# A change to a kernel

A Trainium2 kernel in Tile. Each change is traced through the code before it is run; then its result is given, and at the end why.

## The inputs

From the reference program:

~~~python
D_MODEL = 1024
BATCH = 1
SEQ = 512
DEPTH = 1
N_META = 16
EPS = 1e-6
D_FF = 2816
MLA_HEADS = 8
MLA_Q_RANK = 256
MLA_KV_RANK = 128
MLA_NOPE = 64
MLA_ROPE = 32
MLA_V = 64
ROPE_THETA = 10000.0
Q_BLOCK = 128
GDN_HEADS = 8
GDN_DK = 64
GDN_DV = 64
CONV_K = 4
CHUNK = 64
SPLITS = (MLA_Q_RANK, MLA_KV_RANK, MLA_ROPE,
          GDN_HEADS * GDN_DK, GDN_HEADS * GDN_DK, GDN_HEADS * GDN_DV,
          GDN_HEADS, GDN_HEADS, GDN_HEADS * GDN_DV,
          D_MODEL, D_MODEL)
D_IN = sum(SPLITS)
GDN_CONV_CH = 2 * GDN_HEADS * GDN_DK + GDN_HEADS * GDN_DV
HEAD_DIM = 64
D_MIX = D_MODEL
A_HEADS = D_MIX // 2 // HEAD_DIM
A_KV = A_HEADS // 4
B_HEADS = D_MIX // 2 // HEAD_DIM
B_KV = B_HEADS // 4
D_A = A_HEADS * HEAD_DIM
D_B = B_HEADS * HEAD_DIM
KV_A = A_KV * HEAD_DIM
KV_B = B_KV * HEAD_DIM
N_HEADS_TOTAL = A_HEADS + B_HEADS
SWA_WINDOW = 128
ATTN_BLOCK = 128
CMP_LEN = 32
CMP_STRIDE = 16
CMP_HIDDEN = 256
SEL_LEN = 64
SEL_TOPK = 16
NSA_WINDOW = 512
NSA_Q_CHUNK = 32
def setup_inputs(seed=0):
    out = dict(first_inputs(seed))
    for name, value in second_inputs(seed + 1).items():
        if name != "x":
            out[name + "_2"] = value
    return out
def setup_inputs(seed=0):
    import zlib
    import numpy as np
    out = dict(_drawn_inputs(seed))
    spreads = {}
    factors = {'ffn1_norm': 5.821,
     'mix_norm': 4.563,
     'q_norm': 8.0,
     'kv_norm': 8.0,
     'gdn_norm': 7.908,
     'ffn2_norm': 7.483,
     'final_norm': 2.902,
     'b_ada_2': 8.0,
     'norm_gain_2': 5.818,
     'b_nsa_gate_2': 8.0,
     'q_gain_a_2': 8.0,
     'k_gain_a_2': 8.0,
     'sinks_2': 49.783,
     'q_gain_b_2': 8.0,
     'k_gain_cmp_2': 8.0,
     'k_gain_sel_2': 8.0,
     'k_gain_win_2': 8.0,
     'cmp_pos_k_2': 8.0,
     'cmp_pos_v_2': 3.282,
     'w_cmp_k1_2': 5.766,
     'w_cmp_k2_2': 5.322,
     'rel_bias_2': 4.322}
    for name, (base, spread) in spreads.items():
        noise = np.random.default_rng([zlib.crc32(name.encode()), seed]).standard_normal(out[name].shape)
        drawn = base * np.exp(spread * noise) if base else spread * noise
        out[name] = __import__('jax').numpy.asarray(drawn.astype(out[name].dtype))
    for name, factor in factors.items():
        out[name] = (out[name] * factor).astype(out[name].dtype)
    return out
~~~

## The kernel

This version passes the check below. Parts that the changes do not touch are left out, as marked.

~~~python
import math
from contextlib import ExitStack
from itertools import chain
import numpy as np
import concourse.bass as bass
import concourse.tile as tile
from concourse import mybir
F32 = mybir.dt.float32
F32R = mybir.dt.float32r
U8 = mybir.dt.uint8
AF = mybir.ActivationFunctionType
ALU = mybir.AluOpType
# ... lines 13 to 15 left out
NM = 16
S = 512
NT = S + NM
D = 1024
KD = 8
FF = 2816
KF = FF // 128
HF = KF // 2
EPS = 1e-6
BIG = 1e30
# ... lines 26 to 28 left out
FULL = [(0, 512)]
# ... lines 30 to 36 left out
def _vec(v):
    return np.ascontiguousarray(v.reshape(-1, 128).T)
class Pack:
    def __init__(self):
        self.parts, self.at, self.n = [], {}, 0
    def add(self, name, a):
        a = np.asarray(a, np.float32).reshape(128, -1)
        self.at[name] = (self.n, a.shape[1])
        self.parts.append(a)
        self.n += a.shape[1]
# ... lines 47 to 53 left out
def shape_constants():
# ... lines 55 to 77 left out
    cmp_ = np.zeros((128, 4, 32), np.float32)
# ... lines 79 to 105 left out
def prep(inp):
# ... lines 107 to 118 left out
    seg["ba"] = np.concatenate([seg["b"], seg["a"], np.zeros((D, 48), w.dtype), kr, kr[:, 16:], kr[:, :16]], 1)
    blocks = []
    for n in WIN_ORDER:
        key = n.rstrip("0123456789")
        j = int(n[len(key):] or 0)
        blocks.append(seg[key][:, 128 * j:128 * j + 128].reshape(KD, 128, 128).transpose(1, 0, 2))
    a["win"] = np.ascontiguousarray(np.stack(blocks))
    wq = f("w_uq")[0].reshape(256, 8, 96)
    wq = np.concatenate([wq, wq[:, :, 80:], wq[:, :, 64:80]], 2).reshape(2, 128, 1024)
    wk = f("w_ukv")[0].reshape(128, 8, 128)
    a["wml"] = np.ascontiguousarray(np.stack([np.concatenate([wq[0, :, 256 * p:256 * p + 256], wq[1, :, 256 * p:256 * p + 256],
                                                              wk[:, 2 * p, :64], wk[:, 2 * p + 1, :64]], 1) for p in range(4)]))
    a["wmv"] = np.ascontiguousarray(wk[:, :, 64:].reshape(128, 512))
# ... lines 132 to 138 stand in the diff
    seg = {n: w[:, o[i]:o[i + 1]] for i, n in enumerate(names)}
    a["w2t"] = np.ascontiguousarray(np.concatenate([seg[n] for n in ["qa", "ka", "va", "ks", "vs", "qb", "kw", "vw", "gb"]], 1)
# ... lines 141 to 148 stand in the diff
    for n in ("ffn1_norm", "mix_norm", "q_norm", "kv_norm", "ffn2_norm"):
        v.add(n, _vec(f(n)[0]))
    v.add("final_norm", _vec(f("final_norm")))
# ... lines 152 to 158 stand in the diff
        v.add(n, np.concatenate([f(n)[0], f(n)[0]]))
    for n in "kv":
        v.add("pos" + n, f(f"cmp_pos_{n}_2")[0].reshape(16, 2, 64).transpose(1, 2, 0))
# ... lines 162 to 164 left out
    for i, c in enumerate(packs):
# ... lines 166 to 169 left out
def weave(main, side=(), rate=1.0, fill=(), fill_rate=0.0):
    side, due, fdue = iter(side), 0.0, 0.0
    for _ in main:
        due, fdue = due + rate, fdue + fill_rate
        while due >= 1:
            next(side, None)
            due -= 1
        while fdue >= 1:
            next(fill, None)
            fdue -= 1
    for _ in side:
        fdue += fill_rate
        while fdue >= 1:
            next(fill, None)
            fdue -= 1
def body(tc, A, out, VAT, CAT, tap=lambda name, ap: None):
    nc = tc.nc
    V, SC, G, T, SY = nc.vector, nc.scalar, nc.gpsimd, nc.tensor, nc.sync
    es = ExitStack()
    def pool(name, bufs=1, side="left", st=es, **k):
        return st.enter_context(tc.tile_pool(name=name, bufs=bufs, side=side, **k))
    def scope():
        st = ExitStack()
        es.callback(st.close)
        return st
# ... lines 195 to 197 left out
    wp = pool("weights")
    big = pool("big")
    sm = pool("small", 3)
# ... lines 201 to 205 left out
    C = lambda n: col(cst, CAT, n)
    W = lambda n, j=None: col(vec, VAT, n, j)
    ident, ones = C("ident"), C("ones")
    hst = scope()
    hp = pool("h", st=hst)
    hT = hp.tile([128, KD, NT], F32, name="hT")
    SY.dma_start(out=vec, in_=A["vec"])
    turn = {}
    ALL = "01234567"
    def bank(group=ALL):
        i = turn.get(group, 0)
        turn[group] = i + 1
        b = group[i % len(group)]
        return psum.tile([128, 512], F32, tag="b" + b, name="b" + b)
    feed, fed = [], []
    HW = 640
    def split_weights(src, shape):
        n = int(np.prod(shape[1:]))
        raw = wp.tile([128, 1024], F32, tag="wraw", name="wraw", bufs=RAWS)
        def view(t, dims):
            t = t[:, :int(np.prod(dims))]
            return t.rearrange("p (a b) -> p a b", a=dims[0]) if len(dims) == 2 else t
        SY.dma_start(out=view(raw, shape[1:]), in_=src)
        pieces = [(0, shape[1:])]
        if len(shape) == 3 and shape[1] > 1:
            h = (shape[1] + 1) // 2
# ... lines 232 to 242 stand in the diff
                opened.append(split_weights(*feed.pop(0)))
            piece = next(opened[0], None)
            if piece is None:
                opened.pop()
                continue
            hi, lo, raw, w, views = piece
            SC.activation(hi[:, :w], raw, AF.Copy)
# ... lines 250 to 256 stand in the diff
            n = min(step, K - o)
            feed.append((src[:, o:o + n], (128, n, 128)))
    def split_x(hi, lo, src, scale=None):
        if scale is None:
            SC.activation(hi, src, AF.Copy)
            V.tensor_sub(lo, src, hi.bitcast(F32))
        else:
            SC.activation(hi, src, AF.Copy, scale=scale)
            V.scalar_tensor_tensor(lo, src, scale, hi.bitcast(F32), op0=ALU.mult, op1=ALU.subtract)
    def mm3(ps, wh, wl, xh, xl, start, stop):
        T.matmul(ps, lhsT=wh, rhs=xh, start=start, stop=False)
        T.matmul(ps, lhsT=wh, rhs=xl, start=False, stop=False)
        T.matmul(ps, lhsT=wl, rhs=xh, start=False, stop=stop)
    def parts(hi, lo, cols):
        return [(hi[:, :, o:o + w], lo[:, :, o:o + w]) for o, w in cols]
    def mm_steps(banks, K, xs):
        one = len(banks) > 1 and banks[0].tensor is banks[1].tensor
        k = 0
        while k < K:
            wh, wl = next_w()
# ... lines 277 to 286 left out
    def mm_block(*args):
        for _ in mm_steps(*args):
            pass
    def rpow(dst, src):
        G.tensor_tensor(out=dst, in0=src, in1=C("mhalf")[0:src.shape[0], 0:src.shape[1]], op=ALU.pow)
    def token_rsqrt(acc, blocks, nfeat, name, grp=ALL):
# ... lines 293 to 304 left out
    def rows(dst, r, meta, grp=ALL):
        dg = sm.tile([128, 4, 128], F32, tag="diag", name="diag", bufs=1)
        V.tensor_tensor(out=dg, in0=ident.unsqueeze(1).to_broadcast([128, 4, 128]),
                        in1=r[:, 0:4].unsqueeze(2).to_broadcast([128, 4, 128]), op=ALU.mult)
        p = bank(grp)
        T.matmul(p, lhsT=ones, rhs=dg.rearrange("p a b -> p (a b)"), start=True, stop=True)
        o = NM if meta else 0
        SC.activation(dst[:, o:o + S], p, AF.Copy)
        if meta:
            d2 = sm.tile([NM, NM], F32, tag="diag2", name="diag2", bufs=1)
            V.tensor_scalar(d2, ident[:NM, :NM], r[:NM, 4:5], None, op0=ALU.mult)
            p2 = bank(grp)
            T.matmul(p2[:, :NM], lhsT=ones[:NM, :], rhs=d2, start=True, stop=True)
            SC.activation(dst[:, 0:NM], p2[:, :NM], AF.Copy)
    def add_square(acc, src, first, tp):
        if first:
            SC.activation(acc, src, AF.Square)
        else:
# ... lines 323 to 340 stand in the diff
            gh = gp.tile([128, HF, n_tok], F32R, name="gh")
            gl = gp.tile([128, HF, n_tok], F32R, name="gl")
            turn[ALL] = 0
            for hf in range(2):
                late = None
                for m in range(HF):
                    pg = [bank() for _ in halves]
                    mm_block(pg, KD, xs)
                    if late:
                        next(sc, None)
                        late()
                    pu = [bank() for _ in halves]
                    mm_block(pu, KD, xs)
                    def gated(m=m, pg=pg, pu=pu):
                        g = tp.tile([128, n_tok], F32, tag="g", name="g")
                        u = tp.tile([128, n_tok], F32, tag="u", name="u")
                        t = tp.tile([128, n_tok], F32, tag="t", name="t")
                        for b, (o, w) in zip(pg, halves):
                            V.tensor_mul(g[:, o:o + w], b[:, :w], R[:, o:o + w])
                        SC.activation(t, g, AF.Tanh, scale=0.5)
                        for b, (o, w) in zip(pu, halves):
                            V.tensor_mul(u[:, o:o + w], b[:, :w], R[:, o:o + w])
                        V.scalar_tensor_tensor(g, t, 1.0, g, op0=ALU.add, op1=ALU.mult)
                        V.tensor_mul(u, u, g)
                        split_x(gh[:, m], gl[:, m], u)
                    if hf == m == 0:
                        sc, late = scales(), gated
                        next(sc)
                    else:
# ... lines 370 to 383 stand in the diff
    X = [None, None]
    for i in (1, 0):
        xp = pool(f"xg{i}", side="right", st=(xst, xbst)[i])
        X[i] = tuple(xp.tile([128, KD, HALVES[i][1]], F32R, name=f"x{c}{i}") for c in "hl")
# ... lines 388 to 393 stand in the diff
    for k0, n in ((0, 1), (1, 1), (2, 2), (4, 2), (6, 2)):
        SY.dma_start(out=hT[:, k0:k0 + n], in_=A["xT"][:, k0:k0 + n])
        if k0 in (0, 2):
            prefetch(1 + k0 // 2)
        for k in range(k0, k0 + n):
            split_all(k, "ffn1_norm")
    SY.dma_start(out=cst, in_=A["cst0"])
    def scales1():
        for k in range(KD):
            add_square(accq, hT[:, k], k == 0, sm)
# ... lines 404 to 410 stand in the diff
    for m in range(KD):
        split_all(m, "mix_norm")
        SY.dma_start(out=hD[:, m], in_=hT[:, m, NM:])
    tap("h1", hT)
    if tap("stop1", None):
        return es.close()
    hst.close()
    bD = dram.tile([16, 384], F32, name="bD")
    def distances(tp):
        c5 = tp.tile([128, 768], F32, name="c5", bufs=1)
        SY.dma_start(out=c5[:16], in_=A["cst3"][:16, 768:])
        oh = tp.tile([32, 768], F32, name="oh", bufs=1)
        SY.dma_start(out=oh, in_=A["cst3"][:32, 0:768])
        rel = tp.tile([32, 16], F32, name="rel", bufs=1)
        SY.dma_start(out=rel, in_=A["rel"])
# ... lines 426 to 429 left out
            V.tensor_add(c5[:16, a * 384:a * 384 + 384], p[:16, 0:384], c5[:16, a * 384:a * 384 + 384])
            yield
        for a in range(2):
            SY.dma_start(out=bD[8 * a:8 * a + 8], in_=c5[8 * a:8 * a + 8, a * 384:a * 384 + 384])
    feed.append((A["wmv"], (128, 512)))
    for hp in range(4):
        feed.append((A["wml"][hp], (128, 640)))
    for w in ("wgo", "wmo"):
        for m in range(KD):
            feed_block(A[w][m], 4)
    for m in range(KD):
        feed_block(A["wo"][m], KD)
    feed_ffn("2")
    gst, mst, s2st, ost = scope(), scope(), scope(), scope()
    kp = pool("mixed", st=gst)
# ... lines 445 to 448 left out
    qh = kp.tile([128, 2, S], F32R, name="qh")
    ql = kp.tile([128, 2, S], F32R, name="ql")
    ch = kp.tile([128, NT], F32R, name="ch")
    cl = kp.tile([128, NT], F32R, name="cl")
# ... lines 453 to 461 left out
    XF = [(X[0][0][:, :, NM:], X[0][1][:, :, NM:]), X[1]]
    HF_ = [(0, 256), (256, 256)]
    def win(name, banks, tp, cin=None, half=None):
# ... lines 465 to 467 left out
        xs = X if every else XF if half is None else [XF[half]]
        if every or half is not None:
            pp = [bank(banks) for _ in xs]
        else:
            p = bank(banks)
            pp = [p[:, o:o + w] for o, w in HF_]
        yield from mm_steps(pp, KD, xs)
        yield True
        def scaled(dst, r=slice(0, 128)):
# ... lines 477 to 488 left out
            t = tp.tile([128, NT], F32, tag="ct", name="ct")
# ... lines 490 to 498 left out
        elif key == "z":
            zr = tp.tile([128, S], F32, tag="gr", name="zr")
            scaled(zr)
            t = tp.tile([128, S], F32, tag="gt", name="zt")
            SC.activation(t, zr, AF.Tanh, scale=0.5)
# ... lines 504 to 509 stand in the diff
            SC.activation(gr, gr, AF.Tanh, scale=0.5)
            SY.dma_start(out=thD[:, j + (8 if key == "gg" else 0), o:o + w], in_=gr)
    N_FIRST = 13
    RATE0, RATE1, RATE2, RATE3 = 0.8, 0.7, 1.5, 2.0
    with ExitStack() as st:
        tp = pool("conv_t", 2, side="right", st=st)
        cins = [tp.tile([128, NT + 3], F32, name=f"cin{i}", bufs=1) for i in range(3)]
# ... lines 517 to 540 left out
    hb = lambda ap, n=64: ap.unsqueeze(2).to_broadcast([ap.shape[0], ap.shape[1], n])
    v3 = lambda ap, n: ap.rearrange("p (a b) -> p a b", a=n)
    bk = {"side": "4567", "tree": ("2", "3")}
    def latent():
        grp = bk["side"]
        aq = sm.tile([128, NT], F32, tag="sq", name="aq", bufs=2)
        SC.activation(aq[:, :S], cq[:, 0], AF.Square)
        aq2 = sm.tile([128, NT], F32, tag="sq", name="aq2", bufs=2)
# ... lines 549 to 552 left out
        akv = sm.tile([128, NT], F32, tag="sq", name="akv", bufs=2)
# ... lines 554 to 579 left out
    SY.dma_start(out=cg, in_=A["cst1"])
# ... lines 581 to 604 left out
        V.tensor_scalar(beta, beta, 0.5, 0.5, op0=ALU.mult, op1=ALU.add)
        V.tensor_tensor(out=sa, in0=pv[:, :, 8:16], in1=bc4(W("dt_bias"), 5), op=ALU.add)
        yield
        SC.activation(e1, sa, AF.Abs)
        SC.activation(e1, e1, AF.Exp, scale=-1.0)
        V.tensor_scalar(e2, e1, 2.0, None, op0=ALU.add)
# ... lines 611 to 618 left out
        V.tensor_scalar(sa, sa, 0.0, None, op0=ALU.max)
        V.scalar_tensor_tensor(sa, se, 2.0, sa, op0=ALU.mult, op1=ALU.add)
# ... lines 621 to 634 left out
        gl = ge[:, 64:96].rearrange("p (b j r) -> p b j r", b=4, r=2)
# ... lines 636 to 640 left out
        V.tensor_scalar(hbeta, beta, 0.5, None, op0=ALU.mult)
# ... lines 642 to 645 left out
    def tl(nm, bufs=1, meta=False):
# ... lines 647 to 661 left out
        sq = tl("sqt")
# ... lines 663 to 692 left out
        todo = [("kT", kn, 2), ("nkT", nkb, 1)]
# ... lines 694 to 700 left out
        for nm, src, bufs in todo:
# ... lines 702 to 709 left out
    def tree_inputs(b, d, qs=(0, 1)):
# ... lines 711 to 753 left out
    def tree(b, d):
# ... lines 755 to 759 left out
        for lv in range(1, levels):
            last = lv == levels - 1
# ... lines 762 to 798 left out
    def scan(b, d):
# ... lines 800 to 836 left out
        sq = tl("sqt")
# ... lines 838 to 852 left out
        V.tensor_tensor(out=v3(ot, 8), in0=v3(ot, 8), in1=hb(rs[:, 0:8]), op=ALU.mult)
        yield
        p = bank(bk["side"])
        for j in range(4):
            T.transpose(p[:, j * 128:j * 128 + 128], ot[:, j * 128:j * 128 + 128], ident)
        V.tensor_tensor(out=og[:, :, b * 128:b * 128 + 128], in0=v3(p, 4), in1=zs[:, :, b * 128:b * 128 + 128], op=ALU.mult)
        yield
    D_ = {b: {} for b in (4, 0, 1, 2, 3)}
    side = chain(rates(), chunk_inputs(4, D_[4]), latent(), tree_inputs(4, D_[4]), tree(4, D_[4]), scan(4, D_[4]), chunk_inputs(0, D_[0]))
# ... lines 862 to 867 stand in the diff
        return es.close()
    bk.update(side="456", tree=("01", "23"))
    with ExitStack() as st:
        pools[True] = pool("gdn_b", 1, side="right", st=st)
        fill = gates(1, pools[True], "7")
        weave(tree_inputs(0, D_[0], (0,)), tree_inputs(0, D_[0], (1,)), 1.0, fill, RATE1)
        for b in range(4):
            side = [scan(b - 1, D_[b - 1])] if b else []
# ... lines 876 to 879 left out
        for _ in fill:
# ... lines 881 to 887 left out
    QB, SB, TB, OB = "01", "234", "56", "7"
# ... lines 889 to 893 left out
    SY.dma_start(out=causal, in_=A["cst2"][:, NT:])
    NK = 4
    Kh = [tq.tile([128, NT], F32R, name=f"Kh{i}", bufs=1) for i in range(NK)]
    Kl = [tq.tile([128, NT], F32R, name=f"Kl{i}", bufs=1) for i in range(NK)]
    split_x(Kh[0][64:128], Kl[0][64:128], krope[64:128])
    for i in range(1, NK):
        for t in (Kh, Kl):
            G.tensor_scalar(t[i][64:128], t[0][64:128].bitcast(F32), 1.0, 0.0, op0=ALU.mult, op1=ALU.add)
    wvh, wvl = next_w()
    for j, (o, n) in enumerate(XB + [MB]):
        p = bank(ALL)
        mm3(p[:n], ch[:, o:o + n], cl[:, o:o + n], wvh, wvl, True, True)
        (V.tensor_copy if j % 2 else SC.copy)(Vt[:n, j], p[:n])
    wm, Q = [None], {}
    def project(h):
        par = h % 2
        if par == 0:
            wm[0] = next_w()
        wh, wl = wm[0]
        p = bank(QB)
        for k in range(2):
            c = slice(256 * k + 128 * par, 256 * k + 128 * par + 128)
            mm3(p, wh[:, c], wl[:, c], qh[:, k], ql[:, k], k == 0, k == 1)
        q = tq.tile([128, S], F32, tag="q", name="q")
        V.scalar_tensor_tensor(q, p, -(96.0 ** -0.5), tabk[:, NM:], op0=ALU.mult, op1=ALU.mult)
        Q[h] = tq.tile([128, S], F32R, tag="Qh", name="Qh"), tq.tile([128, S], F32R, tag="Ql", name="Ql")
        split_x(*Q[h], q)
        if par == 0:
            for o, w in [(0, 264), (264, 264)]:
                p = bank(QB)
                mm3(p[:, :w], wh[:, 512:640], wl[:, 512:640], ch[:, o:o + w], cl[:, o:o + w], True, True)
                for a in range(2):
                    i = (h + a) % NK
                    split_x(Kh[i][0:64, o:o + w], Kl[i][0:64, o:o + w], p[64 * a:64 * a + 64, :w])
    def scores(hp, d):
        d["pn"] = []
        for h in (2 * hp, 2 * hp + 1):
            i3 = h % NK
            Qh, Ql = Q.pop(h)
            pn = mp.tile([128, 4, NT], F32, tag="pn", name="pn", bufs=4)
            d["pn"].append(pn)
            for i in (3, 2, 1, 0):
                nk = NM + 128 * (i + 1)
                parts = [(0, nk)] if nk <= 512 else [(0, 264), (264, 264)]
# ... lines 938 to 945 left out
                last = len(parts) - 1
# ... lines 947 to 953 left out
    def outputs(hp, d):
# ... lines 955 to 958 left out
        for par in range(2):
            pm = bank(TB)
# ... lines 961 to 1003 left out
    for hp in range(1, 4):
# ... lines 1005 to 1022 left out
    wst.close()
    tap("om", om)
    if tap("stop4", None):
        return es.close()
    x2st, h2st = scope(), scope()
    x2p = pool("xg2", side="right", st=x2st)
    xh = x2p.tile([128, KD, S], F32R, name="xh2")
# ... lines 1030 to 1035 stand in the diff
        mh, ml = tp.tile([128, KD, S], F32R, name="mh"), tp.tile([128, KD, S], F32R, name="ml")
        for j in range(4):
            split_x(omh[:, j], oml[:, j], om[:, j])
        for m in range(KD):
            ta = tp.tile([128, S], F32, tag="ta", name="ta", bufs=2)
            SY.dma_start(out=ta, in_=thD[:, m])
# ... lines 1042 to 1056 left out
    XS = [(128 * i, 128) for i in range(4)]
    def scales2():
        r = token_rsqrt(accq, XS, D, "r3", "6")
        yield
        rows(R, r, False, "7")
    tap("h2", h2)
    if tap("stop5", None):
# ... lines 1064 to 1098 stand in the diff
    tok(1536, 280)
    for i in range(2, 4):
        feed_block(A["w2f"][i], KD)
# ... lines 1102 to 1155 stand in the diff
        yield
        rows(accq, ssv[:, 4:8], False, "7")
        yield
        for m in range(KD):
            V.scalar_tensor_tensor(h2[:, m], h2[:, m], W("final_norm", m), accx, op0=ALU.mult, op1=ALU.mult)
            SY.dma_start(out=xD[:, m], in_=h2[:, m])
# ... lines 1162 to 1165 left out
    qan = bp.tile([128, 4, 512], F32, name="qan")
# ... lines 1167 to 1170 left out
    for t in VC:
        G.memset(t, 0.0)
    qga = bp.tile([128, 2], F32, name="qga")
    V.tensor_scalar(qga[:, 0:1], W("q_gain_a_2", 0), -0.125, None, op0=ALU.mult)
    V.tensor_scalar(qga[:, 1:2], W("q_gain_b_2", 0), -0.125, None, op0=ALU.mult)
    nsink = bp.tile([128, 8], F32, name="nsink")
    V.tensor_scalar(nsink, W("sinks_2"), -1.0, None, op0=ALU.mult)
# ... lines 1178 to 1188 stand in the diff
                    T.matmul(pp[tb][:, :n], lhsT=xl[:, k, t], rhs=wh[:, 0], start=False, stop=k == 7)
                yield
        def head_norm(ps, n):
            sq = tp.tile([128, 512], F32, tag="hsq", name="hsq")
            r = tp.tile([128, 16], F32, tag="hr", name="hr", bufs=4)
            o = 0
            for p in ps:
                w = p.shape[1]
                SC.activation(sq[:, o:o + w], p, AF.Square)
                o += w
            V.reduce_sum(r[:, 0:n], v3(sq[:, :o], n), axis=AX.X)
            V.tensor_scalar(r[:, 0:n], r[:, 0:n], 1.0 / 64, EPS, op0=ALU.mult, op1=ALU.add)
            rpow(r[:, 8:8 + n], r[:, 0:n])
            return r[:, 8:8 + n]
# ... lines 1203 to 1228 left out
        def post_kw(pp):
# ... lines 1230 to 1235 left out
            SC.activation(GB, GB, AF.Tanh, scale=0.5)
# ... lines 1237 to 1239 left out
            yield from keys(pp, 0, rr, kw)
            p = bank(TG)
            T.matmul(p[:, 0:96], lhsT=C("flip"), rhs=GB.rearrange("p a b -> p (a b)"), start=True, stop=True)
# ... lines 1243 to 1253 stand in the diff
            yield from mm_steps([p], KD, [(xh, xl)])
            kt = tp.tile([128, S], F32, tag="kt", name="kt")
            SC.activation(kt, p, AF.Copy)
            k2 = tp.tile([128, 2, S], F32, tag="kc2", name="kc2")
            G.memset(k2[64:128, :, S - 1:S], 0.0)
            for g in range(2):
                SY.dma_start(out=k2[0:64, g], in_=kt[64 * g:64 * g + 64])
                SY.dma_start(out=k2[64:128, g, 0:S - 1], in_=kt[64 * g:64 * g + 64, 1:S])
            w2 = tp.tile([128, 2, 64], F32, tag="wc2", name="wc2")
            SY.dma_start(out=w2, in_=A["wc2" + "kv"[i]])
            cmp_.append((k2, w2))
        def flat_c(i):
# ... lines 1266 to 1268 left out
            for g in range(2):
                src = cmp_[i][0][:, g].rearrange("p (n c s) -> p c n s", n=32, c=8, s=2)[:, :, :, 0]
                for u in range(2):
                    V.tensor_tensor(out=fl[:, 8 * u:8 * u + 8, g, 0:31], in0=src[:, :, u:u + 31],
                                    in1=hb(pos[:, 8 * u:8 * u + 8], 31), op=ALU.add)
                yield
            fh = tp.tile([128, 1024], F32R, tag="fh", name="fh")
            fo = tp.tile([128, 1024], F32R, tag="fo", name="fo")
# ... lines 1277 to 1309 stand in the diff
                        V.tensor_copy(VC[g][32 * j:32 * j + 32, j], p[32 * g:32 * g + 32, :64])
                yield
                return
            sq = tp.tile([64, 64], F32, tag="csq", name="csq")
            r = tp.tile([64, 4], F32, tag="cr", name="cr")
            SC.activation(sq, p[:64, :64], AF.Square, accum_out=r[:, 0:1])
            V.tensor_scalar(r[:, 1:2], r[:, 0:1], 1.0 / 64, EPS, op0=ALU.mult, op1=ALU.add)
            rpow(r[:, 2:3], r[:, 1:2])
            yield
            kd = tp.tile([64, 2, 64], F32, tag="kd", name="kd")
            for a in range(2):
                V.tensor_scalar(kd[:, a], p[:64, :64], r[:, 2:3], None, op0=ALU.mult)
            yield
            p = bank(TG)
            T.transpose(p[:, 0:64], kd.rearrange("p a b -> p (a b)"), ident[:64, :64])
            for g in range(2):
                split_x(KSh[g][:, 0:32], KSl[g][:, 0:32], p[:, 32 * g:32 * g + 32], W("k_gain_cmp_2", 0))
            yield
        def gate_z(i, grp):
            p = bank(grp)
            yield from mm_steps([p], KD, [(xh, xl)])
# ... lines 1331 to 1353 stand in the diff
    tap("qan", qan); tap("qbn", qbn); tap("zz", zz); tap("GB", GB)
    tap("ks0", KSh[0].bitcast(F32)); tap("ks1", KSh[1].bitcast(F32)); tap("vc0", VC[0]); tap("vc1", VC[1])
    if tap("stop8", None):
        return es.close()
    yst = scope()
    yp = pool("y", st=yst)
# ... lines 1360 to 1365 left out
    with ExitStack() as st:
        tp = pool("at_t", 1, st=st)
# ... lines 1368 to 1382 left out
        def queries_a(hp):
            p = queries(qan, hp)
            qh = tp.tile([128, S], F32R, tag="qs", name="qh", bufs=4)
            ql = tp.tile([128, S], F32R, tag="qs", name="ql", bufs=4)
            split_x(qh, ql, p, qga[:, 0:1])
            shared[hp] = qh, ql
        def queries_b(hp):
            p = queries(qbn, hp)
            qs = []
            for par in range(2):
                q = tp.tile([128, S], F32R, tag="qs", name="qs", bufs=4)
                hi, lo = rs[par], rs[1 - par]
# ... lines 1395 to 1398 left out
        def scores_a(hp, d):
# ... lines 1400 to 1406 left out
            qh, ql = shared[hp]
            for par in range(2):
# ... lines 1409 to 1416 left out
                for i in (3, 2, 1, 0):
# ... lines 1418 to 1420 left out
                    qs = slice(i * 128, i * 128 + 128)
                    p = bank(SG)
                    mm3(p[:, c0:256], qh[rs[par], qs], ql[rs[par], qs], KAh[g][rs[par], k0:k1], KAl[g][rs[par], k0:k1], True, True)
                    V.tensor_tensor_reduce(out=pn[:, i, c0:256], in0=p[:, c0:256], in1=ba_[par][:, c0:256], op0=ALU.add, op1=ALU.min,
                                           scale=1.0, scalar=nsink[:, h:h + 1], accum_out=mx[:, i:i + 1])
# ... lines 1426 to 1451 left out
        bias = [tp.tile([128, 512], F32, name=f"bias{i}") for i in range(4)]
# ... lines 1453 to 1579 left out
    feeds, A = {}, {}
# ... lines 1581 to 1583 left out
        A[name] = nc.dram_tensor(key, a.shape, mybir.dt.from_np(a.dtype), kind="ExternalInput").ap()
# ... lines 1585 to 1589 left out
~~~

## The check

Each version is built for the chip and then run in the instruction-level simulator with its race detector on. The run must end, and the outputs must be finite and agree with the reference within bounds. A version can fail by a data race, a semaphore race, a deadlock, NaN or inf, wrong values, a read of memory that it has not written, or a refusal by the build. The simulator fills memory that was never written with NaN and refuses most reads of bytes that still belong to an earlier tile. Tile gives a tile its slot at its first write; tiles of one tag take their slots in the order in which the code first writes them, while other ready work may be reordered; a deadlock over slots is found when the kernel is built. The race detector takes semaphore waits and drains, with what follows from them, as order. Queue order serves between TensorE's matmuls and transposes, except in the row-tile case below; on another engine it does not order a compute instruction's write after an earlier compute instruction's read, whatever the distance. It also counts as data races, when nothing orders them, two engines on one PSUM bank and 32-partition quadrant, reads included; two matmuls from different row tiles of one tiling mode into one bank and quadrant; and two Pool instructions in which different Q7 cores both read or both write the same 16 partitions, the cores being counted from each operand's start partition. A wait on an engine's compute instruction covers its earlier compute instructions. Most reads of SBUF or PSUM bytes last written under another tensor's name are refused, padding included.

## Change 1, to the kernel above

~~~diff
--- before.py
+++ after.py
@@ -132,7 +132,8 @@
     a["wmo"] = _cols(f("w_mla_o")[0], KD)
     a["wgo"] = _cols(f("w_gdn_o")[0], KD)
     a["wo"] = _cols(f("w_out")[0], KD)
-    a["wada"] = np.ascontiguousarray(f("w_ada_2")[0].reshape(KD, 128, 3072))
+    a["wada"] = np.ascontiguousarray(f("w_ada_2")[0].T.reshape(24, 128, D))
+    a["crow"] = np.ascontiguousarray(np.broadcast_to(f("c_2")[0][None], (128, D)))
     w = f("w_in_2")[0]
     o = np.cumsum([0, 512, 128, 128, 512, 512, 128, 128, 128, 128, 128, 128, 512, 24])
     names = ["qa", "ka", "va", "za", "qb", "kc", "vc", "ks", "vs", "kw", "vw", "zb", "gb"]
@@ -141,8 +142,8 @@
                                     .reshape(KD, 128, 512 * 3 + 280))
     a["w2f"] = _cols(np.concatenate([seg[n] for n in ["kc", "vc", "za", "zb"]], 1), 10)
     a["wo2"] = _cols(f("w_out_2")[0], KD)
+    a["wc1"] = np.ascontiguousarray(np.concatenate([f(f"w_cmp_{n}1_2")[0].reshape(16, 128, 256) for n in "kv"], 2).transpose(1, 0, 2))
     for n in "kv":
-        a["wc1" + n] = np.ascontiguousarray(f(f"w_cmp_{n}1_2")[0].reshape(16, 128, 256).transpose(1, 0, 2))
         a["wc2" + n] = np.ascontiguousarray(f(f"w_cmp_{n}2_2")[0].reshape(2, 128, 64).transpose(1, 0, 2))
     a["rel"] = np.ascontiguousarray(f("rel_bias_2"))
     v = Pack()
@@ -152,7 +153,6 @@
     v.add("conv", f("conv_w")[0].T.reshape(12, 128, 4).transpose(1, 0, 2))
     for n in ("a_log", "dt_bias", "sinks_2", "b_nsa_gate_2"):
         v.add(n, np.broadcast_to(f(n)[0][None], (128, f(n).shape[1])))
-    v.add("c", _vec(f("c_2")[0]))
     v.add("bada", _vec(f("b_ada_2")[0]))
     v.add("ng2", _vec(f("norm_gain_2")[0]))
     for n in ("gdn_norm", "q_gain_a_2", "k_gain_a_2", "q_gain_b_2", "k_gain_cmp_2", "k_gain_sel_2", "k_gain_win_2"):
@@ -232,11 +232,16 @@
             pieces = [(0, (h, shape[2])), (h * shape[2], (shape[1] - h, shape[2]))]
         for o, dims in pieces:
             n = int(np.prod(dims))
-            hi = wp.tile([128, HW], F32R, tag="whi", name="whi", bufs=HALF)
-            lo = wp.tile([128, HW], F32R, tag="wlo", name="wlo", bufs=HALF)
+            made[0] += 1
+            more = extra[0] is not None and made[0] % (HALF + 1) == 0
+            hi, lo = [extra[0].tile([128, HW], F32R, tag=t + "x", name=t + "x", bufs=1) if more else
+                      wp.tile([128, HW], F32R, tag=t, name=t, bufs=HALF) for t in ("whi", "wlo")]
             yield hi, lo, raw[:, o:o + n], n, [view(t, dims) for t in (hi, lo)]
     RAWS, HALF, AHEAD = 3, 3, 2
     opened = []
+    extra, made = [None], [0]
+    def close_extra():
+        extra[0] = None
     def prefetch(n):
         while len(fed) < n and (feed or opened):
             if not opened:
@@ -250,7 +255,7 @@
             V.tensor_sub(lo[:, :w], raw, hi[:, :w].bitcast(F32))
             fed.append(views)
     def next_w():
-        prefetch(AHEAD + 1)
+        prefetch(AHEAD + 1 + (extra[0] is not None))
         return fed.pop(0)
     def feed_block(src, K, step=8):
         for o in range(0, K, step):
@@ -323,18 +328,20 @@
             q = tp.tile([128, src.shape[1]], F32, tag="sq", name="sq", bufs=2)
             SC.activation(q, src, AF.Square)
             V.tensor_add(acc, acc, q)
+    N_ENDS = 3
+    ENDS = [(0, 256), (256, 256)]
     def feed_ffn(n):
         for hf in range(2):
             for m in range(HF):
                 for q in range(2):
                     feed_block(A["wgu" + n][hf * HF + m, q], KD, 8 if feed else 4)
-            for m in range(KD):
-                feed_block(A["wdn" + n][m, :, hf * HF:(hf + 1) * HF], HF)
+            for m in list(range(KD)) + (list(range(KD - N_ENDS, KD)) if n == "2" and hf == 1 else []):
+                feed_block(A["wdn" + n][m, :, hf * HF:(hf + 1) * HF], HF, 6)
     feed_ffn("1")
     GATES = [f"g{c}{i}" for c in "mg" for i in range(8)]
     for name in WIN_ORDER + GATES:
         feed_block(A["win"][WIN_ORDER.index(name)], KD)
-    def ffn(h, n_tok, halves, xs, scales, done, step=None):
+    def ffn(h, n_tok, halves, xs, scales, done, step=None, ends=()):
         with ExitStack() as st:
             gp = pool("ffn_g", st=st)
             tp = pool("ffn_t", 2, st=st)
@@ -370,14 +377,17 @@
                         late = gated()
                     if step:
                         step()
-                for m in range(KD):
-                    pd = [bank() for _ in halves]
-                    mm_block(pd, HF, parts(gh, gl, halves))
-                    for b, (o, w) in zip(pd, halves):
+                todo = [(m, halves) for m in range(KD)]
+                if hf == 1 and ends:
+                    todo = todo[:-N_ENDS] + [(m, [e]) for e in ends for m in range(KD - N_ENDS, KD)]
+                for m, cols in todo:
+                    pd = [bank() for _ in cols]
+                    mm_block(pd, HF, parts(gh, gl, cols))
+                    for b, (o, w) in zip(pd, cols):
                         hs = h[:, m, o:o + w]
                         V.scalar_tensor_tensor(hs, b[:, :w], 0.25, hs, op0=ALU.mult, op1=ALU.add)
                     if hf == 1:
-                        done(m, tp)
+                        done(m, tp, cols[0][0], sum(w for _, w in cols))
     R = big.tile([128, NT], F32, name="R")
     accq = big.tile([128, NT], F32, name="accq")
     xbst, xst = scope(), scope()
@@ -388,6 +398,8 @@
     def split_all(k, name):
         for (hi, lo), (o, w) in zip(X, HALVES):
             split_x(hi[:, k], lo[:, k], hT[:, k, o:o + w], W(name, k))
+    wxst = scope()
+    extra[0] = pool("weights_x1", side="right", st=wxst)
     warm = sm.tile([128, 8], F32, tag="tv", name="warm")
     V.memset(warm, 0.0)
     SC.activation(warm, warm, AF.Tanh)
@@ -404,7 +416,7 @@
         r = token_rsqrt(accq, XB + [MB], D, "r1", "6")
         yield
         rows(R, r, True, "7")
-    def next1(m, tp):
+    def next1(m, tp, o, w):
         add_square(accq, hT[:, m], m == 0, tp)
     ffn(hT, NT, HALVES, X, scales1, next1)
     hD = dram.tile([128, KD, S], F32, name="hD")
@@ -504,6 +516,8 @@
             V.scalar_tensor_tensor(zs[:, j], t, 1.0, zr, op0=ALU.add, op1=ALU.mult)
             G.tensor_scalar(zs[:, j], zs[:, j], W("gdn_norm", 0), 0.5, op0=ALU.mult, op1=ALU.mult)
         else:
+            if name == "gg6" and half == 0:
+                close_extra()
             o, w = HF_[half]
             gr = tp.tile([128, w], F32, tag="ga", name="gr", bufs=3)
             V.tensor_mul(gr, pp[0][:, :w], R[:, NM + o:NM + o + w])
@@ -862,6 +876,7 @@
     gates = lambda half, tp, banks: chain(*[win(n, banks, tp, None, half) for n in GATES])
     weave(chain(*[win(n, "01", gtp) for n in WIN_ORDER[N_FIRST:-16]], gates(0, gtp, "01")), side, RATE0)
     ost.close()
+    wxst.close()
     xst.close()
     tap("s2", s2); tap("krope", krope[64:128]); tap("ba", ba); tap("zs", zs)
     if tap("stop2", None):
@@ -1030,6 +1045,7 @@
     xl = x2p.tile([128, KD, S], F32R, name="xl2")
     h2p = pool("h2", side="right", st=h2st)
     h2 = h2p.tile([128, KD, S], F32, name="h2")
+    extra[0] = pool("weights_x2", side="right", st=h2st)
     with ExitStack() as st:
         tp = pool("merge", 1, st=st)
         omh, oml = tp.tile([128, 4, S], F32R, name="omh"), tp.tile([128, 4, S], F32R, name="oml")
@@ -1064,35 +1080,42 @@
         return es.close()
     ast = scope()
     apl = pool("ada", side="right", st=ast)
-    madd = apl.tile([128, 3, 1024], F32, name="madd")
-    csil = apl.tile([128, 8], F32, name="csil")
-    SC.activation(csil, W("c"), AF.Tanh, scale=0.5)
+    mdp = pool("mod")
+    mod = mdp.tile([128, 24], F32, name="mod")
+    csil = apl.tile([128, D], F32, name="csil")
+    ct = apl.tile([128, D], F32, tag="wada", name="ct", bufs=3)
+    SY.dma_start(out=ct, in_=A["crow"])
+    SC.activation(csil, ct, AF.Tanh, scale=0.5)
     V.tensor_scalar(csil, csil, 0.5, 0.5, op0=ALU.mult, op1=ALU.add)
-    V.tensor_mul(csil, csil, W("c"))
-    ada_todo = [(k, q) for k in range(KD) for q in range(3)]
+    V.tensor_mul(csil, csil, ct)
+    ada_todo = list(range(24))
     def ada_step():
         if not ada_todo:
             return
-        k, q = ada_todo.pop(0)
-        raw = apl.tile([128, 1024], F32, tag="wada", name="wada", bufs=2)
-        SY.dma_start(out=raw, in_=A["wada"][k, :, q * 1024:(q + 1) * 1024])
-        if k == 0:
-            V.tensor_scalar(madd[:, q], raw, csil[:, 0:1], None, op0=ALU.mult)
-        else:
-            V.scalar_tensor_tensor(madd[:, q], raw, csil[:, k:k + 1], madd[:, q], op0=ALU.mult, op1=ALU.add)
-    mdp = pool("mod")
+        q = ada_todo.pop(0)
+        raw = apl.tile([128, D], F32, tag="wada", name="wada", bufs=3)
+        SY.dma_start(out=raw, in_=A["wada"][q])
+        V.tensor_tensor_reduce(out=raw, in0=raw, in1=csil, op0=ALU.mult, op1=ALU.add, scale=1.0, scalar=0.0,
+                               accum_out=mod[:, q:q + 1])
     accx = accq[:, :S]
     accf = mdp.tile([128, S], F32, name="accf")
-    def next2(m, tp):
-        add_square(accx, h2[:, m], m == 0, tp)
-        q = tp.tile([128, S], F32, tag="sq", name="sqf", bufs=2)
-        SC.activation(q, h2[:, m], AF.Square, scale=W("final_norm", m))
+    def next2(m, tp, o, w):
+        c = slice(o, o + w)
+        add_square(accx[:, c], h2[:, m, c], m == 0, tp)
+        q = tp.tile([128, S], F32, tag="sq", name="sqf", bufs=2)[:, :w]
+        SC.activation(q, h2[:, m, c], AF.Square, scale=W("final_norm", m))
         if m == 0:
             V.tensor_copy(accf, q)
         else:
-            V.tensor_add(accf, accf, q)
+            V.tensor_add(accf[:, c], accf[:, c], q)
+        if o and m < KD - 1:
+            next(halves2[0])
+        if m == KD - 1 and not o:
+            halves2.append(stats(0))
+            halves2.append(stats(1))
     tok = lambda c0, n: [feed.append((A["w2t"][2 * k:2 * k + 2, :, c0:c0 + n].rearrange("k p c -> p k c"), (128, 2, n)))
                          for k in range(4)]
+    tok(512, 512)
     tok(512, 512)
     for i in range(2):
         feed_block(A["w2f"][i], KD)
@@ -1102,54 +1125,70 @@
     tok(0, 512)
     for i in range(4):
         feed_block(A["w2f"][4 + i], KD)
-        for c in range(2):
-            c4 = 8 * (i % 2) + 4 * c
-            feed.append((A["wc1" + "kv"[i // 2]][:, c4:c4 + 4], (128, 4, 256)))
+        for c in range(4 * i, 4 * i + 4, 2):
+            feed.append((A["wc1"][:, c:c + 2], (128, 2, 512)))
     tok(1024, 512)
     for i in range(8, 10):
         feed_block(A["w2f"][i], KD)
     for m in range(KD):
         feed_block(A["wo2"][m], KD)
-    mod = mdp.tile([128, 24], F32, name="mod")
     g2 = mdp.tile([128, 8], F32, name="g2")
     hgate = mdp.tile([128, 8], F32, name="hgate")
-    def modulation(qs, p):
-        for q in qs:
-            T.matmul(p[:, q:q + 1], lhsT=madd[:, q // 8, (q % 8) * 128:(q % 8) * 128 + 128], rhs=ones[:, 0:1], start=True, stop=True)
     steps = []
     def step2():
         steps.append(1)
-        ada_step()
-        if len(steps) > 3:
+        if len(steps) > 2:
             ada_step()
-    ffn(h2, S, FULL, [(xh, xl)], scales2, next2, step2)
+            ada_step()
+        if len(steps) == HF + 5:
+            modulated()
+    ssv = mdp.tile([128, 8], F32, name="ssv")
+    rf = mdp.tile([128, 8], F32, name="rf")
+    halves2 = []
+    def modulated():
+        V.tensor_add(mod, mod, W("bada"))
+        V.scalar_tensor_tensor(g2, mod[:, 8:16], 1.0, W("ng2"), op0=ALU.add, op1=ALU.mult)
+        V.tensor_mul(g2, g2, W("final_norm"))
+        V.tensor_scalar(hgate, mod[:, 16:24], 0.5, None, op0=ALU.mult)
+    def stats(e):
+        o, w = ENDS[e]
+        c = slice(o, o + w)
+        j0, j1 = slice(2 * e, 2 * e + 2), slice(4 + 2 * e, 6 + 2 * e)
+        p = bank("6")
+        for j in (2 * e, 2 * e + 1):
+            t = slice(128 * j, 128 * j + 128)
+            T.matmul(p[:, j:j + 1], lhsT=accx[:, t], rhs=ones[:, 0:1], start=True, stop=True)
+            T.matmul(p[:, 4 + j:5 + j], lhsT=accf[:, t], rhs=ones[:, 0:1], start=True, stop=True)
+        V.tensor_scalar(ssv[:, j0], p[:, j0], 1.0 / D, EPS, op0=ALU.mult, op1=ALU.add)
+        V.tensor_scalar(ssv[:, j1], p[:, j1], 1.0 / D, None, op0=ALU.mult)
+        V.scalar_tensor_tensor(ssv[:, j1], ssv[:, j0], EPS, ssv[:, j1], op0=ALU.mult, op1=ALU.add)
+        rpow(rf[:, j0], ssv[:, j1])
+        dg = sm.tile([128, 4, 128], F32, tag="diag", name="diag", bufs=1)[:, 0:2]
+        V.tensor_tensor(out=dg, in0=ident.unsqueeze(1).to_broadcast([128, 2, 128]),
+                        in1=rf[:, j0].unsqueeze(2).to_broadcast([128, 2, 128]), op=ALU.mult)
+        yield
+        p = bank("7")
+        T.matmul(p[:, :w], lhsT=ones, rhs=dg.rearrange("p a b -> p (a b)"), start=True, stop=True)
+        SC.activation(R[:, c], p[:, :w], AF.Copy)
+        yield
+        for m in range(KD):
+            a = sm.tile([128, NT], F32, tag="sq", name="hm", bufs=2)[:, :w]
+            if m % 2:
+                G.tensor_scalar(a, h2[:, m, c], g2[:, m:m + 1], 1.0, op0=ALU.mult, op1=ALU.mult)
+                G.tensor_tensor(out=a, in0=a, in1=R[:, c], op=ALU.mult)
+            else:
+                V.scalar_tensor_tensor(a, h2[:, m, c], g2[:, m:m + 1], p[:, :w], op0=ALU.mult, op1=ALU.mult)
+            SC.activation(xh[:, m, c], a, AF.Identity, bias=mod[:, m:m + 1])
+            V.scalar_tensor_tensor(xl[:, m, c], a, mod[:, m:m + 1], xh[:, m, c].bitcast(F32), op0=ALU.add, op1=ALU.subtract)
+            if m % 2:
+                yield
+    ffn(h2, S, FULL, [(xh, xl)], scales2, next2, step2, ENDS)
     tap("h3", h2)
     if tap("stop6", None):
         return es.close()
+    weave(halves2[0])
     bp = pool("b2")
-    pm, p = bank("5"), bank("6")
-    modulation(range(14), pm)
-    for j, (o, n) in enumerate(XS):
-        T.matmul(p[:, j:j + 1], lhsT=accx[:, o:o + n], rhs=ones[:, 0:1], start=True, stop=True)
-        T.matmul(p[:, 4 + j:5 + j], lhsT=accf[:, o:o + n], rhs=ones[:, 0:1], start=True, stop=True)
-    modulation(range(14, 24), pm)
-    ssv = bp.tile([128, 8], F32, name="ssv")
-    rf = bp.tile([128, 8], F32, name="rf")
-    V.tensor_scalar(ssv[:, 0:4], p[:, 0:4], 1.0 / D, EPS, op0=ALU.mult, op1=ALU.add)
-    V.tensor_scalar(ssv[:, 4:8], p[:, 4:8], 1.0 / D, None, op0=ALU.mult)
-    V.scalar_tensor_tensor(ssv[:, 4:8], ssv[:, 0:4], EPS, ssv[:, 4:8], op0=ALU.mult, op1=ALU.add)
-    rpow(rf[:, 4:8], ssv[:, 4:8])
-    V.tensor_add(mod, pm[:, 0:24], W("bada"))
-    V.scalar_tensor_tensor(g2, mod[:, 8:16], 1.0, W("ng2"), op0=ALU.add, op1=ALU.mult)
-    V.tensor_mul(g2, g2, W("final_norm"))
-    rows(R, rf[:, 4:8], False, "7")
-    V.tensor_scalar(hgate, mod[:, 16:24], 0.5, None, op0=ALU.mult)
     ast.close()
-    for m in range(KD):
-        a = sm.tile([128, NT], F32, tag="sq", name="hm", bufs=2)[:, :S]
-        V.scalar_tensor_tensor(a, h2[:, m], g2[:, m:m + 1], R[:, :S], op0=ALU.mult, op1=ALU.mult)
-        SC.activation(xh[:, m], a, AF.Identity, bias=mod[:, m:m + 1])
-        V.scalar_tensor_tensor(xl[:, m], a, mod[:, m:m + 1], xh[:, m].bitcast(F32), op0=ALU.add, op1=ALU.subtract)
     xD = dram.tile([128, KD, S], F32, name="xD")
     def residual():
         rpow(ssv[:, 4:8], ssv[:, 0:4])
@@ -1178,11 +1217,12 @@
     TG = "67"
     with ExitStack() as st:
         tp = pool("pr_t", 2, st=st)
-        def tok_group(n, pp, grp):
-            pp += [bank(grp) for _ in range(4)]
+        def tok_group(n, pp, grp, tbs=range(4)):
+            if not pp:
+                pp += [bank(grp) for _ in range(4)]
             for k in range(KD):
                 wh, wl = next_w()
-                for tb in range(4):
+                for tb in tbs:
                     t = slice(tb * 128, tb * 128 + 128)
                     T.matmul(pp[tb][:, :n], lhsT=xh[:, k, t], rhs=wh[:, 0], start=k == 0, stop=False)
                     T.matmul(pp[tb][:, :n], lhsT=xh[:, k, t], rhs=wl[:, 0], start=False, stop=False)
@@ -1243,11 +1283,14 @@
             V.tensor_copy(GB, v3(p[:, 0:96], 4))
             yield from keys_t(kw, KWh, KWl, 0, W("k_gain_win_2", 0))
         def post_q(pp, dst):
-            for tb in range(4):
-                r = head_norm([pp[tb]], 8)
-                yield
-                V.tensor_tensor(out=v3(dst[:, tb], 8), in0=v3(pp[tb], 8), in1=hb(r), op=ALU.mult)
-                yield
+            r = []
+            for tb in range(5):
+                if tb < 4:
+                    r.append(head_norm([pp[tb]], 8))
+                    yield
+                if tb:
+                    V.tensor_tensor(out=v3(dst[:, tb - 1], 8), in0=v3(pp[tb - 1], 8), in1=hb(r[tb - 1]), op=ALU.mult)
+                    yield
         cmp_ = []
         def raw_c(i):
             p = bank("45")
@@ -1277,33 +1320,34 @@
             split_x(fh, fo, fl.rearrange("p a b c -> p (a b c)"))
             cmp_[i] += (fh, fo)
             yield
-        def first_c(i):
+        def first_c(hd):
             p = bank("4")
-            fh, fo = cmp_[i][2:]
-            for c2 in range(8):
+            for c in range(16):
                 wh, wl = next_w()
-                for c in range(2):
-                    cc = 2 * c2 + c
-                    ls = slice(cc * 64, cc * 64 + 64)
-                    T.matmul(p[:64, :256], lhsT=fh[:, ls], rhs=wh[:, c], start=cc == 0, stop=False)
-                    T.matmul(p[:64, :256], lhsT=fh[:, ls], rhs=wl[:, c], start=False, stop=False)
-                    T.matmul(p[:64, :256], lhsT=fo[:, ls], rhs=wh[:, c], start=False, stop=cc == 15)
-                yield
-            hd = tp.tile([64, 256], F32, tag="hd", name="hd")
-            SC.activation(hd, p[:64, :256], AF.Tanh, scale=0.5)
-            V.scalar_tensor_tensor(hd, hd, 1.0, p[:64, :256], op0=ALU.add, op1=ALU.mult)
-            cmp_[i] += (hd,)
-        def second_c(i):
-            w2, hd = cmp_[i][1], cmp_[i][4]
+                ls = slice(c * 64, c * 64 + 64)
+                for i in range(2):
+                    cs = slice(256 * i, 256 * i + 256)
+                    for x, w, last in ((2, wh, False), (2, wl, False), (3, wh, c == 15 and i == 1)):
+                        T.matmul(p[:64, cs], lhsT=cmp_[i][x][:, ls], rhs=w[:, 0, cs], start=c == i == 0 and x == 2 and w is wh, stop=last)
+                yield
+            h = tp.tile([64, 512], F32, tag="hd", name="hd", bufs=1)
+            SC.activation(h, p[:64], AF.Tanh, scale=0.5)
+            V.scalar_tensor_tensor(h, h, 1.0, p[:64], op0=ALU.add, op1=ALU.mult)
+            hd.append(h)
+        def second_c(hd):
+            p = bank(TG)
+            for c in range(4):
+                T.transpose(p[:, c * 64:c * 64 + 64], hd[0][:, c * 128:c * 128 + 128], ident[:64, :64])
+            hT_ = tp.tile([128, 256], F32, tag="hdT", name="hdT", bufs=1)
+            SC.activation(hT_, p[:, 0:256], AF.Copy, scale=0.5)
+            yield
+            for i in (1, 0):
+                yield from second_of(i, hT_)
+        def second_of(i, hT_):
+            w2 = cmp_[i][1]
             p = bank(TG)
             for c in range(2):
-                T.transpose(p[:, c * 64:c * 64 + 64], hd[:, c * 128:c * 128 + 128], ident[:64, :64])
-            hT_ = tp.tile([128, 128], F32, tag="hdT", name="hdT")
-            SC.activation(hT_, p[:, 0:128], AF.Copy, scale=0.5)
-            yield
-            p = bank(TG)
-            for c in range(2):
-                T.matmul(p[:64, :64], lhsT=hT_[:, c * 64:c * 64 + 64], rhs=w2[:, c], start=c == 0, stop=c == 1)
+                T.matmul(p[:64, :64], lhsT=hT_[:, (2 * i + c) * 64:(2 * i + c) * 64 + 64], rhs=w2[:, c], start=c == 0, stop=c == 1)
             if i == 1:
                 for g in range(2):
                     for j in range(4):
@@ -1331,23 +1375,25 @@
             t = tp.tile([128, S], F32, tag="kt", name="zt")
             SC.activation(t, p, AF.Tanh, scale=0.5)
             V.scalar_tensor_tensor(zz[:, i], t, 1.0, p, op0=ALU.add, op1=ALU.mult)
-        def mixed():
-            for i in range(2):
-                f = first_c(i)
-                for j in range(2):
-                    yield from gate_z(2 + 2 * i + j, "5")
-                    for _ in range(4):
-                        next(f)
-                        yield
-                next(f, None)
+        def mixed(hd):
+            f = first_c(hd)
+            for j in range(4):
+                yield from gate_z(2 + j, "5")
+                for _ in range(4):
+                    next(f)
+                    yield
+            next(f, None)
         kv, kw, qa, qb = [], [], [], []
-        weave(tok_group(512, kv, "0123"))
+        weave(tok_group(512, kv, "0123", (0, 1)), halves2[1], 1.0)
+        weave(tok_group(512, kv, "0123", (2, 3)))
         weave(chain(raw_c(0), raw_c(1)), post_kv(kv), 2.4)
         weave(tok_group(280, kw, "0123"), chain(flat_c(0), flat_c(1)), 0.7)
         weave(chain(gate_z(0, "45"), gate_z(1, "45")), post_kw(kw), 1.3)
         weave(tok_group(512, qa, "0123"), residual(), 1.1)
-        weave(mixed(), post_q(qa, qan), 0.5)
-        weave(tok_group(512, qb, "0123"), chain(second_c(0), second_c(1)), 0.9)
+        hd = []
+        weave(mixed(hd), post_q(qa, qan), 0.5)
+        weave(tok_group(512, qb, "0123"), second_c(hd), 0.9)
+        close_extra()
         weave(chain(gate_z(6, "45"), gate_z(7, "45")), post_q(qb, qbn), 1.0)
     h2st.close()
     x2st.close()
~~~

### Trace

1. Hunks in order.
 - Inputs: `wada` is transposed to (24,128,1024), `crow` is new, `wc1` joins k and v to (128,16,512), and vec column `c` goes.
 - `split_weights`: every fourth piece takes tags `whix`/`wlox` of an extra pool; `next_w` looks one further ahead.
 - `feed_ffn`/`ffn`: wdn steps of 6, blocks 5 to 7 of the second FFN fed twice, the last three outputs done in two column ends.
 - Pools `weights_x1` and `weights_x2` (right side), `close_extra` at gg6 and after qb.
 - Ada: VectorE reductions into `mod`, with no `madd` and no matmuls.
 - `next2`, `stats`, `modulated`: final statistics and modulation per half, banks 6 and 7.
 - `tok_group` with `tbs`, the shared `first_c`/`second_c`, `post_q` skewed by one.

2. Feed against use, FFN 2, hf 1. Fed: m = 0..7, then 5, 6, 7. Used: `todo[:-N_ENDS]` gives 0..4, then (5,6,7) for columns 0..255 and (5,6,7) for 256..511. That is 0,1,2,3,4,5,6,7,5,6,7, a match. A block of HF=11 becomes 6+5 k-tiles, split 3,3,3,2; the widest piece is 384 of 640 and the raw is 768 of 1024. The inner lines of `mm_steps` are left out, but its `while k < K` took 4,4,2,1 before.

3. Is a piece's slot asked for before its holder can be freed? With the extra pool on from the start, pieces 1,2,3 go to `wp`, 4 to `whix`, 5 to piece 1's slot: piece n+4 follows n. `next_w` for n makes at most n+3, which needs n-1, whose matmuls are already written. Without extra, n+2 needs n-1. Both steady states close.

4. The first switch-off. FFN 1 makes 46+32+44+32 = 154 pieces (its first block gives four). Each win block gives two. `close_extra()` runs after gg6's matmuls, with three pieces ahead: gg7's two and the first of half 1's gm0. The last is number 154+2L+1, L being the length of `WIN_ORDER`: odd, so never a multiple of 4, and in `wp`. gg7's second may be extra, but it is consumed before `wxst.close()`. The next piece made follows gg6's second or gg7's first, both already used. No view outlives the pool.

5. The switch-on at merge. Two pieces are fed; the next `next_w` makes two more. If neither is a multiple of 4, the second needs the slot of the piece being popped, whose matmuls stand later in the code. With L = 36 (from the segment widths) that is 283 on 280's slot. Is it a deadlock? The blocked writes are `SC.activation(hi...)` and `V.tensor_sub(lo...)` of 283; 280's matmuls depend on neither. They are on TensorE and may be scheduled as ready work, after which the slot is freed. No cycle, merely a wait. At the next call 284 goes to `whix`, and 285 follows 281, already used.

6. The second switch-off: after qb three pieces of gates 6 and 7 are ahead, and both gates are consumed before `h2st.close()`. Right-side order is x2, h2, weights_x2, ada, with `ast` closed first; earlier `wxst` closes before `xst`. Nesting holds among the printed pools.

7. PSUM tags in the end of FFN 2. `turn[ALL] = 0`, one bank per block: 22+8+22 = 52 before the last down projection. m=0..4 take indices 52..56; (5,e0) 57, bank 1; (6,e0) 2; (7,e0) 3; (5,e1) 4; (6,e1) 5; (7,e1) index 62, bank 6. `stats(0)` starts after (5,e1), takes bank 6 and reads it fully before its first yield. After (6,e1) it takes bank 7 and holds it into `weave(halves2[0])`. Does anything written between use 7? Only (7,e1), on 6. Bank 7 is clear. `stats(1)` runs beside `tok_group` on 0 to 3, and finishes in that weave.

8. Are the statistics complete? `halves2` is filled when m = 7, o = 0, so columns 0..255 of `accx` and `accf` have all eight terms; `stats(1)` runs after the FFN. `accf` is first copied whole at m=0 with w=512. `stats(e)` writes and reads p columns 2e, 2e+1 and 4+2e, 5+2e only. `R[:, c]` is overwritten after the last `gated` read in code, an order Tile keeps.

9. `mod`: steps 3 to 14 run two `ada_step` each, 24 in all; `modulated()` is at step HF+5 = 16 of 22. All 24 columns are written first, and `g2` and `mod` precede any read in `stats`. Value: row q*128+p of the transposed weight dotted with the silu row, the old chunk order. `ct` is loaded before use; three slots rotate. Output equal to `in0` is an exact overlap and two-source ops have no two-port mode, so no half runs ahead. The Trainium skill limits a VectorE instruction to one PSUM tensor input; `h2`, `p` meets that, and the Pool branch uses SBUF `R` since GpSimd cannot touch PSUM.

10. `tok_group` twice: `tok(512, 512)` is fed twice, 8 pieces each. The first call reads xh columns 0..255, finished by `weave(halves2[0])`; the second reads 256..511, finished by the first weave's side. `if not pp` keeps the four banks; tb 2 and 3 get `start` at k=0 in their call. `hr` has four slots against two live in `post_q`.

11. `first_c`: per gate two gate pieces then four wc1 pieces of (1,512); four gates give 16, as `next(f)` takes 16. Only the first matmul has start. Does i=1 add onto stale data? The Trainium skill states that first_mm clears the bits of the whole 2 KiB bank over the written quadrants, so columns 256..511 overwrite at their first matmul, then add. All 512 columns of 64 partitions are written before `p[:64]` is read. `second_c` makes four 64-column transposes over 128 partitions; `(2 * i + c) * 64` picks k at 0..127 and v at 128..255.

12. Space: the ada pool goes from 20,512 to 16,384 bytes per partition, `weights_x2` adds 5,120; ssv and rf only move. `weights_x1` adds 5,120 in phase one, and `weights_x2` stays through the projections. The totals rest on left-out lines and cannot be formed.

13. No fault found. The riskiest new access is bank 7 held by `stats(0)` across (7,e1), closed by `turn[ALL] = 0`, which puts that block on bank 6; next is 283's wait, free of a cycle. A pass is forecast; a space refusal or a slot deadlock remains the smaller risk.

Verdict before the run: it passes the check (chance of passing: 82 in 100).

### Result

The version passed the check.

## Why change 1 passed

A near version read memory that it had not written, or went out of bounds:

~~~text
RuntimeError: Attempt to read data for sbuf tensor mod_11057 (id: 1348) accessed memory that's potentially conflicting with
  - zs_4631 (line 459, 
~~~

From that version to this one (the hunks that bear on the fault; 6 others are left out):

~~~diff
--- before.py
+++ after.py
@@ -1140,5 +1141,5 @@
             ada_step()
             ada_step()
-        if len(steps) == HF:
+        if len(steps) == HF + 5:
             modulated()
     ssv = mdp.tile([128, 8], F32, name="ssv")
~~~

The place most easily broken is the moment of `modulated()`. Its first line, `V.tensor_add(mod, mod, W("bada"))`, reads all 24 columns of `mod`, and each `ada_step()` writes just one through `accum_out=mod[:, q:q + 1]`. From `if len(steps) > 2` two columns are written per step, so steps 3 to 14 write the 24. `if len(steps) == HF + 5` calls it at step 16 of 22, two steps after the last column.

The near version had `if len(steps) == HF`. At step 11, nine steps have written 18 columns, and columns 18 to 23 have no writer yet. Its message names `mod` as the tensor read and `zs`, an earlier tile, as what its bytes potentially conflict with. The reading instruction is not shown; that `tensor_add` is likely the one. The rule comes from the check and the message: most reads of bytes that still belong to an earlier tile are refused. Had it run on (not run), the later reductions would have overwritten columns 18 to 23 of `mod` without their bias, and six of the eight columns of `hgate` would have been formed from bytes of `mod` that no reduction had written. The 6 other differing hunks are left out here as not bearing on the fault.

On a chip. No chip run of this version is shown, and a pass in the simulator leaves that open.

The trace in hindsight. The forecast was right. Step 9 decided it: 12 steps of two reductions give 24 columns by step 14, ahead of step 16. Step 13 ranked bank 7 and piece 283's wait as riskier, though the near version's break was at the place step 9 closed. The pass settles, for build and simulator, the slot wait of step 5, which rested on a judgement that matmuls of the popped piece would be scheduled, and the space total of step 12, which could not be formed. Steps 2, 6 and 12 leaned on left-out lines.

To carry over. When per-column results are produced a few per step and one later instruction reads the whole tile, count the columns finished at the step that triggers the read, including the delay before production starts.
